# A change to a kernel

A Trainium2 kernel in raw Bass. Each change is traced through the code before it is run; then its result is given, and at the end why.

## The inputs

From the reference program:

~~~python
D_MODEL = 1024
BATCH = 1
SEQ = 256
DEPTH = 1
CHUNK = 64
PLE_DIM = 256
EPS = 1e-6
D_SGU = 1024
SGU_BLOCK = 128
SGU_HEADS = 8
SGU_HEAD_DIM = D_SGU // SGU_HEADS
D_CONV = 1024
CONV_WIDTH = 31
D_POOL = 1024
POOL_WINDOWS = (2, 4, 8, 16)
POOL_GROUPS = len(POOL_WINDOWS)
POOL_GROUP_DIM = D_POOL // POOL_GROUPS
N_BRANCH = 3
D_IN = 2 * D_SGU + 2 * D_CONV + D_POOL + N_BRANCH * D_MODEL
SPLITS = (2 * D_SGU, 2 * D_SGU + 2 * D_CONV, 2 * D_SGU + 2 * D_CONV + D_POOL)
D_FF = -(-8 * D_MODEL // (3 * 256)) * 256
HEAD_DIM = 64
N_HEADS_DIL = 8
N_HEADS_SB = 8
D_DIL = N_HEADS_DIL * HEAD_DIM
D_SB = N_HEADS_SB * HEAD_DIM
D_MIX = D_DIL + D_SB
DILATION_PATTERNS = ((128, 1), (512, 4), (2048, 16))
SB_BLOCK = 128
N_GROUPS = 4
EXPERTS_PER_GROUP = 8
N_EXPERTS = N_GROUPS * EXPERTS_PER_GROUP
TOP_K = 2
D_FF_EXPERT = D_MODEL // 2
MOE_BLOCK = 128
NORM_EPS = 1e-6
_drawn_inputs = setup_inputs
def setup_inputs(seed=0):
    out = dict(first_inputs(seed))
    for name, value in second_inputs(seed + 1).items():
        if name != "x":
            out[name + "_2"] = value
    return out
def setup_inputs(seed=0):
    import zlib
    import numpy as np
    out = dict(_drawn_inputs(seed))
    spreads = {}
    factors = {'g_sgu_v': 3.193,
     'b_sgu_v': 8.0,
     'b_dw': 3.369,
     'b_conv_ln': 6.66,
     'b_ada_2': 3.798,
     'g_mix_2': 8.0,
     'g_dil_out_2': 8.0,
     'g_sb_out_2': 8.0,
     'g_ffn_2': 8.0,
     'g_final_2': 2.873}
    for name, (base, spread) in spreads.items():
        noise = np.random.default_rng([zlib.crc32(name.encode()), seed]).standard_normal(out[name].shape)
        drawn = base * np.exp(spread * noise) if base else spread * noise
        out[name] = __import__('jax').numpy.asarray(drawn.astype(out[name].dtype))
    for name, factor in factors.items():
        out[name] = (out[name] * factor).astype(out[name].dtype)
    return out
~~~

## The kernel

This version passes the check below. Parts that the changes do not touch are left out, as marked.

~~~python
from contextlib import ExitStack
import numpy as np
import concourse.bass as bass
from concourse import mybir
F32 = mybir.dt.float32
F32R = mybir.dt.float32r
ALU = mybir.AluOpType
ACTF = mybir.ActivationFunctionType
AX = mybir.AxisListType.X
T = 256
D = 1024
NFF = 22
NE = 32
EPS = 1e-6
WIN = (2, 4, 8, 16)
# ... lines 16 to 18 left out
def constants():
    p = np.arange(128)
    at, parts, n = {}, [], 0
    def put(name, a):
        nonlocal n
        a = np.asarray(a, np.float32).reshape(128, -1)
        at[name] = (n, a.shape[1])
        parts.append(a)
        n += a.shape[1]
# ... lines 28 to 40 left out
    put("invc", np.tile(np.stack([1.0 / np.minimum(np.arange(1, 17), w) for w in WIN]).reshape(1, -1), (128, 1)))
# ... lines 42 to 44 left out
    put("iota", np.tile(np.arange(32)[None], (128, 1)))
    return np.concatenate(parts, 1), at
class Tok:
    def __init__(self, sem, val):
        self.sem, self.val = sem, val
def flat(waits):
    for w in waits:
# ... lines 52 to 55 left out
class Queue:
    def __init__(self, sem, chained):
        self.sem, self.chained, self.n, self.items, self.last = sem, chained, 0, [], None
    def op(self, fn, *waits):
        if self.chained and self.last:
            waits = (*waits, self.last)
        self.n += 1
        self.last = Tok(self.sem, self.n)
        self.items.append((fn, waits, (self.sem, 1)))
        return self.last
    def quiet(self, fn, *waits):
        self.items.append((fn, waits, None))
    def dma(self, dst, src, sem, *waits):
        self.items.append((lambda e: e.dma_start(dst, src), waits, (sem, 16)))
    def wait(self, *waits):
        self.items.append((None, waits, None))
    def emit(self, eng):
        seen = {}
        for fn, waits, inc in self.items:
            need = {}
            for w in flat(waits):
# ... lines 77 to 87 left out
def program(nc, I, out, const_at):
    with ExitStack() as ctx:
# ... lines 90 to 93 left out
        PE, ACT, DVE, POOL, SP = (Queue(sem("s_" + n), n in ("act", "dve", "pool"))
                                  for n in ("pe", "act", "dve", "pool", "sp"))
        sems = {}
        def dsem(name):
            if name not in sems:
                sems[name] = [sem("d_" + name), 0]
            sems[name][1] += 16
            return sems[name][0]
        def dtok(name):
            return Tok(*sems[name])
        ps = [ctx.enter_context(nc.psum_tensor(f"ps{i}", [128, 512], F32)) for i in range(8)]
        ps_free = [[] for _ in range(8)]
        ps_next = [0]
        ps_held = set()
        def bank():
            i = ps_next[0]
            while i in ps_held:
                i = (i + 1) % 8
            ps_next[0] = (i + 1) % 8
            return i
        base = (nc.sbuf_base + 31) // 32 * 32
        def at(name, off, n, dt=F32, parts=128):
            assert base + 4 * (off + n) <= nc.sbuf_usable_end, (name, off, n)
            return nc.alloc_sbuf_tensor_at(name, [parts, n], dt, offset=base + 4 * off)[:, :]
        def cols(w, a, n):
            return w[:, a:a + n].rearrange("(k p) n -> p k n", p=128)
        def k8(t):
            return t.rearrange("p (k n) -> p k n", k=8)
        O_X, O_RAW, O_SPL, O_XA, O_XB, O_AR = 3456, 5504, 15744, 23936, 28032, 32128
        TOP = 53208
        cst_w = const_at["iota"][0] + const_at["iota"][1]
        CST = at("cst", 0, 2056)
        def c_(name):
            o, n = const_at[name]
            return CST[:, o:o + n]
        ident, ones, mean = c_("ident"), c_("ones"), c_("mean")
        X = at("X", O_X, 2048).rearrange("p (t n) -> p t n", t=2)
# ... lines 131 to 133 left out
        SPH = [at(f"sph{i}", O_SPL + 4096 * i, 2048, F32R) for i in range(2)]
        SPLO = [at(f"spl{i}", O_SPL + 4096 * i + 2048, 2048, F32R) for i in range(2)]
        XAH, XAL = (k8(at(n, O_XA + 2048 * i, 2048, F32R)) for i, n in enumerate(("xah", "xal")))
        XBH, XBL = (k8(at(n, O_XB + 2048 * i, 2048, F32R)) for i, n in enumerate(("xbh", "xbl")))
        XA, XB = (XAH, XAL), (XBH, XBL)
        sm_at = [0]
        def small(n):
            a = sm_at[0]
            sm_at[0] += n
            assert sm_at[0] <= 640
            return SM[:, a:a + n]
        names = [0]
        def ar(off, n, k=None):
            names[0] += 1
            v = at(f"ar{names[0]}", O_AR + off, n)
# ... lines 149 to 232 stand in the diff
        for name, n in (("g_mix_pre", 8), ("b_dw", 8), ("g_conv_ln", 8), ("b_conv_ln", 8), ("s_pool", 8),
                        ("g_ffn_pre", 8), ("c_2", 8), ("g_mix_2", 8), ("g_dil_out_2", 4), ("g_sb_out_2", 4)):
            row_at[name] = r
            ACT.dma(rows[r:r + n, 0:128], I[name][0].rearrange("(a b) -> a b", b=128), dsem("rows"))
            r += n
        NR = r
        wdw = I["w_dw"][0].rearrange("k o (c p) -> (k o c) p", p=128)
        for j in range(2):
            ACT.dma(rows[0:124, 128 + 128 * j:256 + 128 * j], wdw[124 * j:124 * j + 124, :], dsem("rows"))
        def col(name, k):
            a = row_at[name] + k
            return COL[:, a:a + 1]
        def tap(k, c):
# ... lines 246 to 261 stand in the diff
            for tt in range(2):
                w = waits[0][tt] if isinstance(waits[0], list) else waits[0]
                t = ACT.op(lambda e, tt=tt: e.activation(tmp, X[:, tt, :], ACTF.Square, accum_out=ss[:, tt:tt + 1]),
                           w, *waits[1:])
            t = rstd(ss, 1.0 / D, t)
# ... lines 267 to 272 stand in the diff
                b = bank()
                for k in range(k0, k0 + 2):
                    for tt in range(2):
                        o = (k - k0) * 256 + tt * 128
                        t = PE.op(lambda e, b=b, o=o, s=src(tt, k): e.transpose(ps[b][:, o:o + 128], s, ident),
                                  *waits, *ps_free[b])
                if not isinstance(dst, tuple):
                    v = ps[b][:, :].rearrange("p (k n) -> p k n", k=2)
                    if (k0 // 2) % 2:
                        c = DVE.op(lambda e, k0=k0, v=v: e.tensor_copy(dst[:, k0:k0 + 2, :], v), t)
                    else:
                        c = ACT.op(lambda e, k0=k0, v=v: e.activation(dst[:, k0:k0 + 2, :], v, ACTF.Copy), t)
# ... lines 285 to 340 stand in the diff
                    ps[b][:, 0:n], x, w, start=(k == 0), stop=(k == nk - 1)), *waits, *ps_free[b])
# ... lines 342 to 376 stand in the diff
        CVO = ar(8432, 2048, 8)
        U = ar(10480, 2048, 8)
        V = ar(12528, 2048, 2)
        ZP = ar(14576, 8 * 272, 8)
        ZC = ar(16752, 8 * 272, 8)
        TMP = ar(18928, 1024)
        TMP2 = ar(19952, 1024)
        ZB = ar(6144, 8 * 272, 8)
# ... lines 385 to 392 stand in the diff
        ACT.dma(BV, I["b_sgu_v"][0].partition_broadcast(128), dsem("gv"))
        mz = POOL.op(lambda e: e.memset(CV[:, :, 0:30], 0.0))
        mz2 = POOL.op(lambda e: e.memset(ZP[:, :, 0:16], 0.0))
        taps = []
        def conv(n):
            for _ in range(min(n, len(taps))):
                taps.pop(0)()
        def glu_unit(c):
            def glu(b, t):
# ... lines 402 to 409 left out
                for k in range(1, 31):
                    taps.append(lambda k=k: DVE.op(lambda e: e.scalar_tensor_tensor(
                        out=CVO[:, c, :], in0=CV[:, c, k:k + 256], scalar=tap(k, c), in1=CVO[:, c, :],
                        op0=ALU.mult, op1=ALU.add)))
                return [m, s]
            return glu
        glu_free = [None, None]
# ... lines 417 to 429 stand in the diff
            fm_unit(XA, [], lambda b, t, n=n: [ACT.op(lambda e: e.activation(
                U[:, 2 * n:2 * n + 2, :], pair(b), ACTF.Gelu_apprx_tanh), t)])
            conv(10)
        t_u = ACT.last
        st, mv = small(24), small(4)
        for tt in range(2):
# ... lines 436 to 439 left out
        for tt in range(2):
# ... lines 441 to 443 left out
        for tt in range(2):
# ... lines 445 to 501 left out
        ps_free[bm] = [t_cc]
        SQ = ar(12528, 2048, 8)
        t_sq = ACT.op(lambda e: e.activation(SQ, CVO, ACTF.Square), t_cc, t_mix)
        def branch(src, br, waits, between=None):
            for n in range(4):
# ... lines 507 to 517 left out
                t = fm_unit(src, waits, ev)
# ... lines 519 to 523 left out
        def variance():
# ... lines 525 to 532 left out
            for c in range(8):
                a = ACT.op(lambda e, c=c: e.activation(CVO[:, c, :], CVO[:, c, :], ACTF.Silu,
                                                       bias=col("b_conv_ln", c), scale=col("g_conv_ln", c)), t)
# ... lines 536 to 553 left out
        t_pm = []
# ... lines 555 to 566 left out
        u.freed.append(t)
        t_brc = branch(XA, 2, t_pm)
        for n in range(4):
            t_cs[n] = split_operand(CVO[:, 2 * n:2 * n + 2, :], XB, 2 * n, 2, t_cs[n], t_bra)
        branch(XB, 1, t_cs)
        GR = ar(10480, 1024)
# ... lines 573 to 588 stand in the diff
        t_az = POOL.op(lambda e: e.memset(ADA, 0.0), t_end1)
        ACT.dma(ADA[0:1, :], I["b_ada_2"], dsem("ada"), t_az)
        def ada(m):
            u = take()
            for k in range(8):
                a = DVE.op(lambda e, u=u, k=k, m=m: e.scalar_tensor_tensor(
                    out=ADA[:, 256 * m:256 * m + 256], in0=k8(u.raw)[:, k, :], scalar=cond[:, k:k + 1],
# ... lines 596 to 665 stand in the diff
        t_x3 = t_x3[3]
        MC = small(16)
        b = bank()
        for j in range(16):
            t = PE.op(lambda e, j=j, b=b: e.matmul(ps[b][:, j:j + 1], ADA[:, 128 * j:128 * j + 128], ones[:, 0:1],
                                                   start=True, stop=True), t_ada, *ps_free[b])
        t_mcp = t
        t = DVE.op(lambda e, b=b: e.tensor_copy(MC, ps[b][:, 0:16]), t)
        ps_free[b] = [t]
        t_mc = DVE.op(lambda e: e.scalar_tensor_tensor(out=MC[:, 8:16], in0=MC[:, 8:16], scalar=1.0,
                                                       in1=COL[:, row_at["g_mix_2"]:row_at["g_mix_2"] + 8],
                                                       op0=ALU.add, op1=ALU.mult))
        MR = ADA[:, 2048:6144].rearrange("p (k n) -> p k n", k=4)
        QK = [ar(6144 + 1024 * n, 1024, 4) for n in range(4)]
# ... lines 680 to 702 stand in the diff
            t = PE.op(lambda e, b=b, v=v: e.matmul(ps[b][:, :], ones, v, start=True, stop=True), *ps_free[b], t_ada)
            a = ACT.op(lambda e, b=b, v=v: e.activation(v, ps[b][:, :], ACTF.Copy), t)
            ps_free[b] = [a]
        t_mr = a
        t_in = [DVE.last, ACT.last, PE.last]
        t_qk = {}
        def qk(kind, n):
            dst = QK[("qd", "kd", "qs", "ks").index(kind)]
            fm_unit(XB, hts, lambda b, t: [ACT.op(lambda e: e.activation(
                dst[:, 2 * n:2 * n + 2, :], pair(b), ACTF.Copy), t, t_in)])
# ... lines 713 to 723 stand in the diff
        before, upto = c_("before"), c_("upto")
        S = {}
        def sb_scores(g):
            LA, LB = L4[2 * g], L4[2 * g + 1]
            for h in range(4 * g, 4 * g + 4):
                b = bank()
# ... lines 730 to 766 left out
        def values(P, V_, g, waits):
            b0, b1 = bank(), bank()
            for h in range(4):
                hh, o = (4 * g + h) * 64, h * 64
                PE.quiet(lambda e, h=h, o=o, hh=hh: e.matmul(ps[b0][:, o:o + 64], P[:, h, 0:128],
                                                             V_[:, 0, hh:hh + 64], start=True, stop=True),
                         *waits, *ps_free[b0])
# ... lines 774 to 787 left out
        def di_scores(g):
# ... lines 789 to 804 left out
            for h in range(4):
                for tt, o, n in ((0, 0, 128), (1, 128, 256)):
                    a = ACT.op(lambda e, h=h, tt=tt, o=o, n=n: e.activation(
                        LC[:, h, o:o + n], LC[:, h, o:o + n], ACTF.Exp, bias=mx3[:, tt, hg + h:hg + h + 1],
                        scale=0.125), t)
# ... lines 810 to 850 left out
        di_turn(1)
        di_values(1)
        ss = small(4)
        for n, O in enumerate((OD, OS)):
            for tt in range(2):
                t = ACT.op(lambda e, n=n, O=O, tt=tt: e.activation(TMPA[:, 0:512], O[:, tt, :], ACTF.Square,
# ... lines 857 to 869 stand in the diff
        TMPX = at("tmp4", O_XB, 1024)
        TMPY = at("tmp5", O_XB + 1024, 512)
        t_x4 = []
        for j in range(4):
            tt, nn = j // 2, j % 2
            a = DVE.op(lambda e, b=banks[j], nn=nn: e.tensor_tensor(TMPY, ps[b][:, :],
# ... lines 876 to 884 left out
        ACT.dma(GF2, I["g_ffn_2"][0].partition_broadcast(128), dsem("gf2"), t_at, t_atd)
        ACT.dma(GFI, I["g_final_2"].partition_broadcast(128), dsem("gfi"), t_at, t_atd)
        WR = ar(0, 8 * 36, 8)
        ACT.dma(WR[:, :, 0:4], I["w_group_2"][0].rearrange("(k p) n -> p k n", p=128), dsem("wr"), t_ot)
        ACT.dma(WR[:, :, 4:36], I["w_expert_2"][0].rearrange("(k p) n -> p k n", p=128), dsem("wr"), t_ot)
        H2 = at("h2", O_SPL + 6144, 2048).rearrange("p (t n) -> p t n", t=2)
        HT = k8(at("ht", O_XA, 2048))
# ... lines 892 to 898 left out
        def stream(*pieces):
# ... lines 900 to 902 left out
            for view, src in pieces:
                SP.dma(view(SLOT[i]), src, slot_sem[i], slot_free[i])
# ... lines 905 to 909 left out
        for tt in range(2):
            DVE.op(lambda e, tt=tt: e.tensor_tensor(H2[:, tt, :], H2[:, tt, :], GF2, ALU.mult), *th)
            t = DVE.op(lambda e, tt=tt: e.tensor_tensor(H2[:, tt, :], H2[:, tt, :], MR[:, 1, :], ALU.add))
        hts = to_T(lambda tt, k: H2[:, tt, k * 128:k * 128 + 128], HT, 8, None, t)
        RT = at("RT", 3016, 72).rearrange("p (t n) -> p t n", t=2)
        for tt in range(2):
# ... lines 916 to 942 left out
        hot1, hot2, tmp = (small(64).rearrange("p (t g) -> p t g", t=2) for _ in range(3))
# ... lines 944 to 962 left out
        before, ones = c_("before"), c_("ones")
        PE.quiet(lambda e, b=b: e.matmul(ps[b][:, 0:32], before, AS[:, 0, :], start=True, stop=True), t_as,
                 *ps_free[b])
        PE.quiet(lambda e, b=b: e.matmul(ps[b][:, 32:64], ones, AS[:, 0, :], start=True, stop=False))
# ... lines 967 to 970 left out
        ps_free[b] = [t]
# ... lines 972 to 978 left out
        ps_free[b] = [t]
# ... lines 980 to 997 left out
        def gather(g):
# ... lines 999 to 1010 left out
            done = []
# ... lines 1012 to 1051 left out
        def turn(x):
# ... lines 1053 to 1060 left out
            for tt in range(2):
                v = SW[n][:, tt * 512 + (x % 4) * 128:tt * 512 + (x % 4) * 128 + 128]
                t2 = PE.op(lambda e, b=b, v=v, tt=tt: e.transpose(ps[b][:, 128 + 128 * tt:256 + 128 * tt], v, ident),
# ... lines 1064 to 1073 left out
        def down(x):
# ... lines 1075 to 1077 left out
            bb = [bank(), bank()]
# ... lines 1079 to 1128 left out
        for tt in range(2):
# ... lines 1130 to 1132 left out
        for tt in range(2):
            tg = DVE.op(lambda e, tt=tt: e.tensor_tensor(H2[:, tt, :], H2[:, tt, :], GFI, ALU.mult), dtok("gfi"), *t)
        SP.dma(out[0].rearrange("(t p) d -> p t d", p=128), H2, dsem("out"), tg)
        SP.wait(dtok("out"))
        emit_all()
def general(nc, ctx, I, flag, HT, Y, WL, ring, ps, room):
    TMP, HH = room
    names = ("gpe", "gact", "gdve", "dg", "du", "dd")
    s_pe, s_act, s_dve, s_g, s_u, s_d = sems = [ctx.enter_context(nc.semaphore(n)) for n in names]
    G, U = (ring[n].rearrange("p (k n) -> p k n", k=8) for n in (0, 1))
    W = ring[2].rearrange("p (k n) -> p k n", k=4)
    with nc.If(flag > 0):
        with nc.Fori(0, NE) as x:
            with nc.Block() as block:
                @block.sync
                def _(eng):
# ... lines 1149 to 1152 left out
                def _(eng):
# ... lines 1154 to 1169 left out
                def _(eng):
                    for f in range(4):
                        eng.wait_ge(s_pe, f + 1)
                        eng.activation(TMP[:, f * 256:f * 256 + 256], ps[f][:, 0:256], ACTF.Silu).then_inc(s_act, 1)
                @block.vector
                def _(eng):
# ... lines 1176 to 1179 left out
                    for j in range(4):
                        y = Y[:, j // 2, (j % 2) * 512:(j % 2) * 512 + 512]
                        eng.wait_ge(s_pe, 5 + j)
                        eng.scalar_tensor_tensor(out=y, in0=ps[4 + j][:, :], scalar=WL[:, j // 2, bass.ds(x, 1)],
                                                 in1=y, op0=ALU.mult, op1=ALU.add).then_inc(s_dve, 1)
# ... lines 1185 to 1192 left out
def kernel(**inputs):
# ... lines 1194 to 1196 left out
    arrays, I = {}, {}
    for name in _INS:
        a = np.ascontiguousarray(inputs[name])
        arrays[f"in_{name}"] = a
        I[name] = nc.dram_tensor(f"in_{name}", a.shape, mybir.dt.from_np(a.dtype), kind="ExternalInput").ap()
    cst, at = constants()
    arrays["in_cst"] = cst
    I["cst"] = nc.dram_tensor("in_cst", cst.shape, F32, kind="ExternalInput").ap()
# ... lines 1205 to 1208 left out
~~~

## The check

Each version is built for the chip and then run in the instruction-level simulator with its race detector on. The run must end, and the outputs must be finite and agree with the reference within bounds. A version can fail by a data race, a semaphore race, a deadlock, NaN or inf, wrong values, a read of memory that it has not written, or a refusal by the build. The simulator fills memory that was never written with NaN and refuses most reads of bytes that still belong to an earlier tile.

## Change 1, to the kernel above

~~~diff
--- before.py
+++ after.py
@@ -149,84 +149,92 @@
             return v if k is None else v.rearrange("p (k n) -> p k n", k=k)
         raw_sem = [sem(f"d_raw{i}") for i in range(NRAW)]
         raw_n = [0] * NRAW
-        units, loaded, split_at, took, n_split = [], [0], [0], [0], [0]
-        spl_free = [[], []]
-        lo_engines = []
+        units, took, n_split = [], [0], [0]
+        spl_free = [[[], []], [[], []]]
         class Unit:
-            def __init__(self, pieces, split, lo):
-                self.pieces, self.split, self.lo, self.freed = pieces, split, lo, []
-        def plan(pieces, split=True, lo="pool"):
-            units.append(Unit(pieces, split, lo))
-        def load_all():
-            for v, u in enumerate(units):
+            def __init__(self, pieces, half, lo):
+                self.pieces, self.half, self.lo, self.freed = pieces, half, lo, []
+        def by_columns(r, h):
+            return k8(r)[:, :, 128 * h:128 * h + 128]
+        def by_rows(r, h):
+            return r[:, 1024 * h:1024 * h + 1024]
+        def plan(pieces, half=by_columns, lo="pool"):
+            units.append(Unit(pieces, half, lo))
+        def load_all(a, b):
+            for v in range(a, b):
+                u = units[v]
                 i = v % NRAW
                 for view, src in u.pieces:
                     SP.dma(view(RAW[i]), src, raw_sem[i], units[v - NRAW].freed if v >= NRAW else None)
                     raw_n[i] += 16
                 u.raw, u.tok = RAW[i], Tok(raw_sem[i], raw_n[i])
         def do_split(u):
-            if not u.split or hasattr(u, "hi"):
+            if not u.half or hasattr(u, "hi"):
                 return
             i = n_split[0] % 2
             n_split[0] += 1
-            u.i = i
-            u.hi, u.lo_ = SPH[i], SPLO[i]
-            w = u.width
-            a = ACT.op(lambda e: e.activation(u.hi[:, 0:w], u.raw[:, 0:w], ACTF.Copy), u.tok, spl_free[i])
+            u.i, u.hi, u.lo_, u.ready = i, SPH[i], SPLO[i], []
             q = POOL if u.lo == "pool" else DVE
-            u.ready = q.op(lambda e: e.tensor_tensor(u.lo_[:, 0:w], u.raw[:, 0:w], u.hi[:, 0:w], ALU.subtract), a)
-            u.freed.append(u.ready)
+            for h in range(2):
+                H, L, R = u.half(u.hi, h), u.half(u.lo_, h), u.half(u.raw, h)
+                a = ACT.op(lambda e, H=H, R=R: e.activation(H, R, ACTF.Copy), u.tok, spl_free[i][h])
+                u.ready.append(q.op(lambda e, H=H, R=R, L=L: e.tensor_tensor(L, R, H, ALU.subtract), a))
+            u.freed.append(u.ready[1])
         def take():
             v = took[0]
             took[0] += 1
             do_split(units[v])
-            for n in range(v + 1, min(v + 3, len(units))):
-                if units[n].split:
+            for n in range(v + 1, min(v + 4, len(units))):
+                if units[n].half:
                     do_split(units[n])
                     break
             return units[v]
-        def done(u, tok):
-            spl_free[u.i] = [tok]
-        def whole(w, a):
-            plan([(k8, cols(w, a, 256))])
+        def done(u, h, tok):
+            spl_free[u.i][h] = [tok]
+        def whole(w, a, half=by_columns):
+            plan([(k8, cols(w, a, 256))], half)
         def halves(w, a, b):
             plan([(lambda r: k8(r)[:, :, 0:128], cols(w, a, 128)), (lambda r: k8(r)[:, :, 128:256], cols(w, b, 128))])
         w_in, w_ff, w_ada, w2 = I["w_in"][0], I["w_ffn_in"][0], I["w_ada_2"][0], I["w_in_2"][0]
         for c in range(8):
             halves(w_in, 2048 + 128 * c, 3072 + 128 * c)
-        for a in [1024 + 256 * n for n in range(4)] + [256 * n for n in range(4)] + [4096 + 256 * n for n in range(4)]:
+        for n in range(4):
+            whole(w_in, 1024 + 256 * n, by_rows)
+        for a in [256 * n for n in range(4)] + [4096 + 256 * n for n in range(4)]:
             whole(w_in, a)
         for n in range(12):
             whole(w_in, 5120 + 256 * n)
         for n in range(4):
             whole(I["w_sgu_out"][0], 256 * n)
         plan([(lambda r: r.rearrange("p (g k n) -> p g k n", g=4, k=2),
-               I["w_pool"][0].rearrange("g (k p) n -> p g k n", p=128))], split=False)
-        for name in ("w_pool_out", "w_conv_out", "w_out"):
+               I["w_pool"][0].rearrange("g (k p) n -> p g k n", p=128))], None)
+        for name, half in (("w_pool_out", by_columns), ("w_conv_out", by_columns), ("w_out", by_rows)):
             for n in range(4):
-                whole(I[name][0], 256 * n)
+                whole(I[name][0], 256 * n, half)
+        n_ada = 0
         for c in range(NFF):
             halves(w_ff, 128 * c, 2816 + 128 * c)
-            if c < 20 or True:
-                plan([(k8, cols(w_ada, 256 * c, 256))], split=False)
-        for c in range(NFF, 24):
-            plan([(k8, cols(w_ada, 256 * c, 256))], split=False)
+            for _ in range(2 if c in (6, 13) else 1):
+                plan([(k8, cols(w_ada, 256 * n_ada, 256))], None)
+                n_ada += 1
         for c in range(11):
             plan([(lambda r: r.rearrange("p (k n) -> p k n", k=2),
-                   I["w_ffn_out"][0][256 * c:256 * c + 256, :].rearrange("(k p) n -> p k n", p=128))])
-        plan([(lambda r: r.rearrange("p (k n) -> p k n", k=2), I["w_ple"][0].rearrange("(k p) n -> p k n", p=128))])
+                   I["w_ffn_out"][0][256 * c:256 * c + 256, :].rearrange("(k p) n -> p k n", p=128))], by_rows,
+                 "pool" if c % 2 else "dve")
+        plan([(lambda r: r.rearrange("p (k n) -> p k n", k=2), I["w_ple"][0].rearrange("(k p) n -> p k n", p=128))],
+             by_rows)
         for n in range(4):
-            whole(I["w_ple_gate"][0], 256 * n)
-        for a in (1536, 2048, 2560, 0, 512, 1024):
-            whole(w2, a)
-            whole(w2, a + 256)
+            whole(I["w_ple_gate"][0], 256 * n, by_rows)
+        for a, half in ((1536, by_columns), (2048, by_columns), (2560, by_rows),
+                        (0, by_columns), (512, by_columns), (1024, by_rows)):
+            whole(w2, a, half)
+            whole(w2, a + 256, half)
         for n in range(4):
-            whole(I["w_out_2"][0], 256 * n)
-        for v, u in enumerate(units):
-            u.width = 2048
-            u.lo = "dve" if v > 20 and v % 2 else "pool"
-        SP.dma(X, I["x"][0].rearrange("(t p) d -> p t d", p=128), dsem("x"))
-        SP.dma(CST[:, 0:cst_w], I["cst"], dsem("cst"))
+            whole(I["w_out_2"][0], 256 * n, by_rows)
+        SP.dma(CST[:, 0:128], I["cst"][:, 0:128], dsem("idn"))
+        SP.dma(CST[:, cst_w - 64:cst_w], I["cst"][:, cst_w - 64:cst_w], dsem("idn"))
+        for tt in range(2):
+            SP.dma(X[:, tt, :], I["x"][0, tt * 128:tt * 128 + 128, :], dsem("x"))
         rows = ar(10472, 384)
         row_at = {}
         r = 0
@@ -246,16 +254,20 @@
             a = NR + k * 8 + c
             return COL[:, a:a + 1]
         bank()
-        cst, rws = dtok("cst"), dtok("rows")
+        idn, rws = dtok("idn"), dtok("rows")
+        load_all(0, 2)
         SP.wait(rws)
-        load_all()
-        PE.quiet(lambda e: e.transpose(ps[0][:, 0:NR], rows[0:NR, 0:128], ident[0:NR, 0:NR]), cst, rws)
+        load_all(2, 5)
+        SP.dma(CST[:, 128:cst_w - 64], I["cst"][:, 128:cst_w - 64], dsem("cst"))
+        cst = dtok("cst")
+        load_all(5, len(units))
+        PE.quiet(lambda e: e.transpose(ps[0][:, 0:NR], rows[0:NR, 0:128], ident[0:NR, 0:NR]), idn, rws)
         PE.quiet(lambda e: e.transpose(ps[0][:, NR:NR + 124], rows[0:124, 128:256], ident[0:124, 0:124]))
         t = PE.op(lambda e: e.transpose(ps[0][:, NR + 124:NR + 248], rows[0:124, 256:384], ident[0:124, 0:124]))
         t_col = DVE.op(lambda e: e.tensor_copy(COL[:, 0:NR + 248], ps[0][:, 0:NR + 248]), t)
         ps_free[0] = [t_col]
         def rstd(ss, scale, *waits):
-            t = ACT.op(lambda e: e.activation(ss, ss, ACTF.Sqrt, bias=c_("eps"), scale=scale), cst, *waits)
+            t = ACT.op(lambda e: e.activation(ss, ss, ACTF.Sqrt, bias=c_("eps"), scale=scale), idn, *waits)
             return DVE.op(lambda e: e.reciprocal(ss, ss), t)
         def norm_scaled(dst, tmp, *waits):
             ss = small(2)
@@ -267,6 +279,40 @@
             a = ACT.op(lambda e: e.activation(dst[:, 1, :], X[:, 1, :], ACTF.Copy, scale=ss[:, 1:2]), t)
             t = DVE.op(lambda e: e.tensor_scalar(dst[:, 0, :], X[:, 0, :], ss[:, 0:1], None, ALU.mult), *waits[1:])
             return [a, t]
+        def scale_of(ss, scale, dg, *waits):
+            t = rstd(ss, scale, *waits)
+            return DVE.op(lambda e: e.tensor_scalar(dg, ident, ss, None, ALU.mult), t)
+        def norm_T(dg, tmp, dst, evac, xw, free, put=None):
+            ss = small(2)
+            banks = [bank() for _ in range(4)]
+            for tt in range(2):
+                t = ACT.op(lambda e, tt=tt: e.activation(tmp[:, 0:1024], X[:, tt, :], ACTF.Square,
+                                                         accum_out=ss[:, tt:tt + 1]), xw[tt], free)
+                t = scale_of(ss[:, tt:tt + 1], 1.0 / D, dg[:, 128 * tt:128 * tt + 128], t)
+                for k in range(8):
+                    o = (k % 2) * 256 + tt * 128
+                    p = PE.op(lambda e, b=banks[k // 2], o=o, k=k, tt=tt: e.matmul(
+                        ps[b][:, o:o + 128], X[:, tt, k * 128:k * 128 + 128], dg[:, 128 * tt:128 * tt + 128],
+                        start=True, stop=True), t, *ps_free[banks[k // 2]])
+            return [put(banks[n], 2 * n, p) if put else out_T(banks[n], dst, 2 * n, evac, p) for n in range(4)]
+        def out_T(b, dst, k0, evac, t):
+            hi, lo = dst
+            vs = [(k, ps[b][:, (k - k0) * 256:(k - k0) * 256 + 256], evac(k) if evac else None)
+                  for k in range(k0, k0 + 2)]
+            for k, v, s in vs:
+                if s is None:
+                    a = ACT.op(lambda e, h=hi[:, k, :], v=v: e.activation(h, v, ACTF.Copy), t)
+                else:
+                    a = ACT.op(lambda e, h=hi[:, k, :], v=v, s=s: e.activation(h, v, ACTF.Copy, scale=s), t, t_col)
+            for k, v, s in vs:
+                h, l = hi[:, k, :], lo[:, k, :]
+                if s is None:
+                    d = DVE.op(lambda e, h=h, l=l, v=v: e.tensor_tensor(l, v, h, ALU.subtract), a)
+                else:
+                    d = DVE.op(lambda e, h=h, l=l, v=v, s=s: e.scalar_tensor_tensor(
+                        out=l, in0=v, scalar=s, in1=h, op0=ALU.mult, op1=ALU.subtract), a)
+            ps_free[b] = [d]
+            return d
         def to_T(src, dst, nk, evac, *waits):
             toks = []
             for k0 in range(0, nk, 2):
@@ -285,56 +331,61 @@
                     ps_free[b] = [c]
                     toks.append(c)
                     continue
-                hi, lo = dst
-                vs = [(k, ps[b][:, (k - k0) * 256:(k - k0) * 256 + 256], evac(k) if evac else None)
-                      for k in range(k0, k0 + 2)]
-                for k, v, s in vs:
-                    if s is None:
-                        a = ACT.op(lambda e, h=hi[:, k, :], v=v: e.activation(h, v, ACTF.Copy), t)
-                    else:
-                        a = ACT.op(lambda e, h=hi[:, k, :], v=v, s=s: e.activation(h, v, ACTF.Copy, scale=s), t)
-                for k, v, s in vs:
-                    h, l = hi[:, k, :], lo[:, k, :]
-                    if s is None:
-                        d = DVE.op(lambda e, h=h, l=l, v=v: e.tensor_tensor(l, v, h, ALU.subtract), a)
-                    else:
-                        d = DVE.op(lambda e, h=h, l=l, v=v, s=s: e.scalar_tensor_tensor(
-                            out=l, in0=v, scalar=s, in1=h, op0=ALU.mult, op1=ALU.subtract), a)
-                ps_free[b] = [d]
-                toks.append(d)
+                toks.append(out_T(b, dst, k0, evac, t))
             return toks
         def split_operand(src, dst, k0, n, wait, *free):
             hi, lo = dst
             a = ACT.op(lambda e: e.activation(hi[:, k0:k0 + n, :], src, ACTF.Copy), wait, *free)
             return DVE.op(lambda e: e.tensor_tensor(lo[:, k0:k0 + n, :], src, hi[:, k0:k0 + n, :], ALU.subtract), a)
-        def products(out_ap, pairs, waits, start=True, stop=True):
+        def products(out_ap, pairs, waits, start=True, stop=True, each=None):
             n = len(pairs)
             for i, ((sh, sl), (mh, ml)) in enumerate(pairs):
                 first, last = start and i == 0, stop and i == n - 1
-                PE.quiet(lambda e, a=sh, b=mh, f=first: e.matmul(out_ap, a, b, start=f, stop=False), *waits)
+                PE.quiet(lambda e, a=sh, b=mh, f=first: e.matmul(out_ap, a, b, start=f, stop=False), *waits,
+                         each[i] if each else None)
                 PE.quiet(lambda e, a=sh, b=ml: e.matmul(out_ap, a, b, start=False, stop=False))
                 t = PE.op(lambda e, a=sl, b=mh, l=last: e.matmul(out_ap, a, b, start=False, stop=l))
             return t
-        def fm_unit(xT, waits, on_bank, nk=8):
+        def fm_unit(xT, xw, on_bank):
             u = take()
             H, L = k8(u.hi), k8(u.lo_)
             b = bank()
             for h in range(2):
                 t = products(ps[b][:, h * 256:h * 256 + 256],
                              [((H[:, k, h * 128:h * 128 + 128], L[:, k, h * 128:h * 128 + 128]),
-                               (xT[0][:, k, :], xT[1][:, k, :])) for k in range(nk)],
-                             [u.ready, *waits, *ps_free[b]])
-            done(u, t)
+                               (xT[0][:, k, :], xT[1][:, k, :])) for k in range(8)],
+                             [u.ready[h], *ps_free[b]], each=[xw[k // 2] for k in range(8)] if xw else None)
+                done(u, h, t)
             ps_free[b] = on_bank(b, t)
             return t
-        def tm_unit(xT, waits, outs, u=None, nk=8):
+        def tm_unit(xT, xw, outs, waits):
+            u = take()
             H, L = k8(u.hi), k8(u.lo_)
-            for tt in range(2):
-                c = slice(tt * 128, tt * 128 + 128)
-                t = products(outs[tt], [((xT[0][:, k, c], xT[1][:, k, c]), (H[:, k, :], L[:, k, :]))
-                                        for k in range(nk)], [u.ready, *waits])
-            done(u, t)
-            return t
+            ts = []
+            for h in range(2):
+                ks = range(4 * h, 4 * h + 4)
+                for tt in range(2):
+                    c = slice(tt * 128, tt * 128 + 128)
+                    t = products(outs[tt], [((xT[0][:, k, c], xT[1][:, k, c]), (H[:, k, :], L[:, k, :]))
+                                            for k in ks], [u.ready[h], *waits], h == 0, h == 1,
+                                 [xw[k // 2] for k in ks] if xw else None)
+                    ts.append(t)
+                done(u, h, t)
+            return ts[2:]
+        def tm_pair(xT, xw):
+            bb = [bank(), bank()]
+            return bb, tm_unit(xT, xw, [ps[b][:, 0:256] for b in bb], [*ps_free[bb[0]], *ps_free[bb[1]]])
+        def wide(xT, outs, waits, first, last):
+            u = take()
+            H, L = (v.rearrange("p (k n) -> p k n", k=2) for v in (u.hi, u.lo_))
+            ts = [None] * 4
+            for k in range(2):
+                for j in range(4):
+                    cc, cn = slice((j // 2) * 128, (j // 2) * 128 + 128), slice((j % 2) * 512, (j % 2) * 512 + 512)
+                    ts[j] = products(ps[outs[j]][:, :], [((xT[0][:, k, cc], xT[1][:, k, cc]), (H[:, k, cn], L[:, k, cn]))],
+                                     [u.ready[k], waits, *ps_free[outs[j]]], first and k == 0, last and k == 1)
+                done(u, k, ts[3])
+            return ts
         def plain(xT, W, nk, tt, b, n, *waits):
             for k in range(nk):
                 t = PE.op(lambda e, x=xT[:, k, tt * 128:tt * 128 + 128], w=W[:, k, :], k=k: e.matmul(
@@ -342,35 +393,33 @@
             return t
         def pair(b):
             return ps[b][:, :].rearrange("p (k n) -> p k n", k=2)
-        def token_major(xT, waits):
+        def token_major(xT, xw):
             banks, toks = [bank() for _ in range(4)], [None] * 4
             for n in range(4):
-                u = take()
                 nn, h = n // 2, n % 2
                 outs = [ps[banks[tt * 2 + nn]][:, h * 256:h * 256 + 256] for tt in range(2)]
-                t = tm_unit(xT, [*waits, *ps_free[banks[nn]], *ps_free[banks[2 + nn]]], outs, u)
-                toks[nn] = toks[2 + nn] = t
+                toks[nn], toks[2 + nn] = tm_unit(xT, xw, outs, [*ps_free[banks[nn]], *ps_free[banks[2 + nn]]])
             return banks, toks
         def post_norm(banks, toks, grow, gtok, tmp):
             ss4, ss = small(4), small(2)
-            for j in range(4):
-                t = ACT.op(lambda e, j=j: e.activation(tmp[:, 0:512], ps[banks[j]][:, :], ACTF.Square,
-                                                       accum_out=ss4[:, j:j + 1]), toks[j], DVE.last)
-            v = ss4.rearrange("p (t n) -> p t n", n=2)
-            t = DVE.op(lambda e: e.tensor_tensor(ss, v[:, :, 0], v[:, :, 1], ALU.add), t)
-            t = rstd(ss, 1.0 / D, t)
-            out_ = []
-            for j in range(4):
-                tt, nn = j // 2, j % 2
-                a = DVE.op(lambda e, j=j, tt=tt, nn=nn: e.scalar_tensor_tensor(
-                    out=tmp[:, 512:1024], in0=ps[banks[j]][:, :], scalar=ss[:, tt:tt + 1],
-                    in1=grow[:, nn * 512:nn * 512 + 512], op0=ALU.mult, op1=ALU.mult), gtok)
-                ps_free[banks[j]] = [a]
-                t = DVE.op(lambda e, tt=tt, nn=nn: e.tensor_tensor(
-                    X[:, tt, nn * 512:nn * 512 + 512], X[:, tt, nn * 512:nn * 512 + 512],
-                    tmp[:, 512:1024], ALU.add))
-                if nn:
-                    out_.append(t)
+            out_, free = [], DVE.last
+            for tt in range(2):
+                for j in (2 * tt, 2 * tt + 1):
+                    t = ACT.op(lambda e, j=j: e.activation(tmp[:, 0:512], ps[banks[j]][:, :], ACTF.Square,
+                                                           accum_out=ss4[:, j:j + 1]), toks[j], free)
+                s1 = ss[:, tt:tt + 1]
+                t = DVE.op(lambda e, tt=tt, s1=s1: e.tensor_tensor(s1, ss4[:, 2 * tt:2 * tt + 1],
+                                                                   ss4[:, 2 * tt + 1:2 * tt + 2], ALU.add), t)
+                t = rstd(s1, 1.0 / D, t)
+                for nn in range(2):
+                    j, c = 2 * tt + nn, slice(nn * 512, nn * 512 + 512)
+                    a = DVE.op(lambda e, j=j, s1=s1, c=c: e.scalar_tensor_tensor(
+                        out=tmp[:, 512:1024], in0=ps[banks[j]][:, :], scalar=s1, in1=grow[:, c],
+                        op0=ALU.mult, op1=ALU.mult), gtok, t)
+                    ps_free[banks[j]] = [a]
+                    t = DVE.op(lambda e, tt=tt, c=c: e.tensor_tensor(X[:, tt, c], X[:, tt, c], tmp[:, 512:1024],
+                                                                     ALU.add))
+                out_.append(t)
             return out_
         G = ar(0, 6144, 24)
         CV = ar(6144, 8 * 286, 8)
@@ -385,8 +434,7 @@
         GV, BV = ar(16752, 1024), ar(17776, 1024)
         WS, WST = ar(0, 1024), ar(1024, 1024)
         BSR = ar(2048, 1024)
-        t = norm_scaled(V, TMP, dtok("x"), t_col)
-        hts = to_T(lambda tt, k: V[:, tt, k * 128:k * 128 + 128], XA, 8, lambda k: col("g_mix_pre", k), *t)
+        hts = norm_T(V[:, 0, :], TMP, XA, lambda k: col("g_mix_pre", k), [dtok("x")] * 2, None)
         ACT.dma(WS.rearrange("p (h j) -> p h j", h=8), I["w_sgu_s"][0].rearrange("h i j -> i h j"), dsem("ws"))
         ACT.dma(BSR[0:1, :], I["b_sgu_s"].rearrange("a h i -> a (h i)"), dsem("ws"))
         ACT.dma(GV, I["g_sgu_v"][0].partition_broadcast(128), dsem("gv"))
@@ -417,13 +465,13 @@
         for c in range(8):
             fm_unit(XA, hts, glu_unit(c))
             conv(11)
+        for q in (PE, DVE, ACT, POOL):
+            q.wait(cst)
         for n in range(4):
-            b = bank()
-            u = take()
-            t = tm_unit(XA, ps_free[b], [ps[b][:, 0:256], ps[b][:, 256:512]], u)
-            a = ACT.op(lambda e, n=n, b=b: e.activation(V[:, :, n * 256:n * 256 + 256], pair(b),
-                                                        ACTF.Gelu_apprx_tanh), t)
-            ps_free[b] = [a]
+            bb, ts = tm_pair(XA, hts)
+            for tt in range(2):
+                ps_free[bb[tt]] = [ACT.op(lambda e, n=n, b=bb[tt], tt=tt: e.activation(
+                    V[:, tt, n * 256:n * 256 + 256], ps[b][:, 0:256], ACTF.Gelu_apprx_tanh), ts[tt])]
             conv(10)
         t_v = ACT.last
         for n in range(4):
@@ -573,16 +621,13 @@
         ACT.dma(GR, I["g_mix_post"][0].partition_broadcast(128), dsem("gmp"), t_bra)
         banks, toks = token_major(XA, merged)
         t_x1 = post_norm(banks, toks, GR, dtok("gmp"), TMP)
-        XS = V
-        t = norm_scaled(XS, TMP2, t_x1, t_pm[3])
-        hts = to_T(lambda tt, k: XS[:, tt, k * 128:k * 128 + 128], XB, 8, lambda k: col("g_ffn_pre", k), *t)
+        hts = norm_T(V[:, 0, :], TMP2, XB, lambda k: col("g_ffn_pre", k), t_x1, t_pm[3])
         t_end1 = [PE.last, DVE.last, ACT.last]
         ADA = ar(0, 6144)
-        FF = ar(6144, NFF * 256, NFF)
-        GR2 = ar(11776, 1024)
-        FS = [tuple(at(f"fs{n}{p}", O_AR + 12800 + 1024 * n + 512 * p, 512, F32R).rearrange("p (k n) -> p k n", k=2)
-                    for p in range(2)) for n in range(2)]
-        TMPF = ar(14848, 1024)
+        GR2 = ar(17408, 1024)
+        FF = [at(f"ff{p}", O_AR + 6144 + 5632 * p, NFF * 256, F32R).rearrange("p (k n) -> p k n", k=NFF)
+              for p in range(2)]
+        TMPF = ar(18432, 1024)
         ACT.dma(GR2, I["g_ffn_post"][0].partition_broadcast(128), dsem("gfp"), t_end1)
         cond = small(8)
         t_c = ACT.op(lambda e: e.activation(cond, COL[:, row_at["c_2"]:row_at["c_2"] + 8], ACTF.Silu))
@@ -596,70 +641,48 @@
                     in1=ADA[:, 256 * m:256 * m + 256], op0=ALU.mult, op1=ALU.add), u.tok, t_c, dtok("ada"))
             u.freed.append(a)
             return a
-        sil = [None, None]
+        sil, t_ff = [None, None], []
+        n_ada = 0
         for c in range(NFF):
             def ffg(b, t, c=c):
                 h = (c % 2) * 512
                 s = ACT.op(lambda e: e.activation(TMPF[:, h:h + 256], ps[b][:, 0:256], ACTF.Silu), t, sil[c % 2],
                            t_end1)
-                m = DVE.op(lambda e: e.tensor_tensor(FF[:, c, :], ps[b][:, 256:512], TMPF[:, h:h + 256],
-                                                     ALU.mult), s)
-                sil[c % 2] = m
+                m = DVE.op(lambda e: e.tensor_tensor(TMPF[:, h + 256:h + 512], ps[b][:, 256:512],
+                                                     TMPF[:, h:h + 256], ALU.mult), s)
+                a = ACT.op(lambda e: e.activation(FF[0][:, c, :], TMPF[:, h + 256:h + 512], ACTF.Copy), m)
+                sil[c % 2] = DVE.op(lambda e: e.tensor_tensor(FF[1][:, c, :], TMPF[:, h + 256:h + 512],
+                                                              FF[0][:, c, :], ALU.subtract), a)
+                t_ff.append(sil[c % 2])
                 return [m, s]
             fm_unit(XB, hts, ffg)
-            ada(c)
-        ada(22)
-        t_ada = ada(23)
-        fs_free = [None, None]
+            for _ in range(2 if c in (6, 13) else 1):
+                t_ada = ada(n_ada)
+                n_ada += 1
         banks = [bank() for _ in range(4)]
-        fs_tok = {}
-        def split_ff(c):
-            fs_tok[c] = split_operand(FF[:, 2 * c:2 * c + 2, :], FS[c % 2], 0, 2, sil[1], fs_free[c % 2])
-        split_ff(0)
         for c in range(11):
-            if c < 10:
-                split_ff(c + 1)
-            u = take()
-            H, L = (v.rearrange("p (k n) -> p k n", k=2) for v in (u.hi, u.lo_))
-            fh, fl = FS[c % 2]
-            for j in range(4):
-                tt, nn = j // 2, j % 2
-                cc, cn = slice(tt * 128, tt * 128 + 128), slice(nn * 512, nn * 512 + 512)
-                toks[j] = products(ps[banks[j]][:, :], [((fh[:, k, cc], fl[:, k, cc]), (H[:, k, cn], L[:, k, cn]))
-                                                        for k in range(2)],
-                                   [u.ready, fs_tok[c], *ps_free[banks[j]]], c == 0, c == 10)
-            done(u, PE.last)
-            fs_free[c % 2] = PE.last
+            toks = wide([f[:, 2 * c:2 * c + 2, :] for f in FF], banks, t_ff[2 * c + 1], c == 0, c == 10)
         t_x2 = post_norm(banks, toks, GR2, dtok("gfp"), TMPF)
-        PR = ar(15872, 512, 2)
+        PR = ar(19456, 512, 2)
+        PT = tuple(at(f"pt{p}", O_AR + 19968 + 512 * p, 512, F32R).rearrange("p (k n) -> p k n", k=2)
+                   for p in range(2))
         ACT.dma(PR, I["p"][0, 0].rearrange("(t p) d -> p t d", p=128), dsem("p"), t_end1)
-        t_ffd = PE.last
-        pts = to_T(lambda tt, k: PR[:, tt, k * 128:k * 128 + 128], FS[0], 2, None, dtok("p"), t_ffd)
+        pts = to_T(lambda tt, k: PR[:, tt, k * 128:k * 128 + 128], PT, 2, None, dtok("p"), t_end1)
         h2 = to_T(lambda tt, k: X[:, tt, k * 128:k * 128 + 128], XA, 8, None, *t_x2)
-        u = take()
-        H, L = (v.rearrange("p (k n) -> p k n", k=2) for v in (u.hi, u.lo_))
         b2 = [bank() for _ in range(4)]
-        for j in range(4):
-            tt, nn = j // 2, j % 2
-            cc, cn = slice(tt * 128, tt * 128 + 128), slice(nn * 512, nn * 512 + 512)
-            t2 = products(ps[b2[j]][:, :], [((FS[0][0][:, k, cc], FS[0][1][:, k, cc]), (H[:, k, cn], L[:, k, cn]))
-                                            for k in range(2)], [u.ready, *pts, *ps_free[b2[j]]])
-        done(u, t2)
+        t2 = wide(PT, b2, pts, True, True)[3]
         t_x3 = []
         for n in range(4):
-            u = take()
-            b = bank()
-            t = tm_unit(XA, [*h2, *ps_free[b]], [ps[b][:, 0:256], ps[b][:, 256:512]], u)
+            bb, ts = tm_pair(XA, h2)
             h = (n % 2) * 512
-            a = ACT.op(lambda e, b=b, h=h: e.activation(TMPF[:, h:h + 512], ps[b][:, :], ACTF.Sigmoid), t,
-                       t_x3[n - 2] if n > 1 else t_x2[1])
-            ps_free[b] = [a]
             for tt in range(2):
-                bb = b2[tt * 2 + n // 2]
-                v = TMPF[:, h + tt * 256:h + tt * 256 + 256]
-                a = DVE.op(lambda e, v=v, bb=bb, n=n: e.tensor_tensor(
-                    v, v, ps[bb][:, (n % 2) * 256:(n % 2) * 256 + 256], ALU.mult), a, t2)
-                ps_free[bb] = [a]
+                v, b, w = TMPF[:, h + tt * 256:h + tt * 256 + 256], bb[tt], b2[tt * 2 + n // 2]
+                a = ACT.op(lambda e, b=b, v=v: e.activation(v, ps[b][:, 0:256], ACTF.Sigmoid), ts[tt],
+                           t_x3[n - 2] if n > 1 else t_x2[1])
+                ps_free[b] = [a]
+                a = DVE.op(lambda e, v=v, w=w, n=n: e.tensor_tensor(
+                    v, v, ps[w][:, (n % 2) * 256:(n % 2) * 256 + 256], ALU.mult), a, t2)
+                ps_free[w] = [a]
                 t = DVE.op(lambda e, v=v, tt=tt, n=n: e.tensor_tensor(
                     X[:, tt, n * 256:n * 256 + 256], X[:, tt, n * 256:n * 256 + 256], v, ALU.add))
             t_x3.append(t)
@@ -680,23 +703,16 @@
         VV = [ar(10240 + 1024 * n, 1024, 2) for n in range(2)]
         TMPA = ar(12288, 1024)
         L4 = [ar(13312 + 1536 * n, 1536, 4) for n in range(4)]
-        XS = ar(13312, 2048, 2)
+        DG = ar(13312, 256)
         HF = ar(15360, 2048, 8)
         OD, OS = ar(0, 1024, 2), ar(1024, 1024, 2)
-        t = norm_scaled(XS, TMPA, t_x3, PE.last, DVE.last)
-        hts = []
-        for k0 in range(0, 8, 2):
-            b = bank()
-            for k in range(k0, k0 + 2):
-                for tt in range(2):
-                    o = (k - k0) * 256 + tt * 128
-                    p = PE.op(lambda e, b=b, o=o, s=XS[:, tt, k * 128:k * 128 + 128]: e.transpose(
-                        ps[b][:, o:o + 128], s, ident), *t, *ps_free[b])
+        def modulated(b, k0, p):
             for k in range(k0, k0 + 2):
                 a = DVE.op(lambda e, k=k, v=ps[b][:, (k - k0) * 256:(k - k0) * 256 + 256]: e.tensor_scalar(
                     HF[:, k, :], v, MC[:, 8 + k:9 + k], MC[:, k:k + 1], ALU.mult, ALU.add), p)
             ps_free[b] = [a]
-            hts.append(split_operand(HF[:, k0:k0 + 2, :], XB, k0, 2, a))
+            return split_operand(HF[:, k0:k0 + 2, :], XB, k0, 2, a)
+        hts = norm_T(DG, TMPA, None, None, [t_x3] * 2, [PE.last, DVE.last], modulated)
         for j in range(8):
             b = bank()
             v = ADA[:, 2048 + 512 * j:2560 + 512 * j]
@@ -713,11 +729,10 @@
             t_qk[kind, n] = ACT.last
         def vv(kind, n):
             dst = VV[("vd", "vs").index(kind)]
-            b = bank()
-            u = take()
-            t = tm_unit(XB, [*hts, *ps_free[b]], [ps[b][:, 0:256], ps[b][:, 256:512]], u)
-            ps_free[b] = [ACT.op(lambda e: e.activation(dst[:, :, 256 * n:256 * n + 256], pair(b), ACTF.Copy), t,
-                                 t_in)]
+            bb, ts = tm_pair(XB, hts)
+            for tt in range(2):
+                ps_free[bb[tt]] = [ACT.op(lambda e, b=bb[tt], tt=tt: e.activation(
+                    dst[:, tt, 256 * n:256 * n + 256], ps[b][:, 0:256], ACTF.Copy), ts[tt], t_in)]
             t_qk[kind, n] = ACT.last
         def head(n, h):
             return QK[n][64 * (h % 2):64 * (h % 2) + 64, h // 2, :]
@@ -857,13 +872,20 @@
                                                                    accum_out=ss[:, 2 * n + tt:2 * n + tt + 1]),
                            DVE.last)
         t = rstd(ss, 1.0 / 512, t)
-        for n, O in enumerate((OD, OS)):
-            for tt in range(2):
-                t = DVE.op(lambda e, n=n, O=O, tt=tt: e.tensor_scalar(O[:, tt, :], O[:, tt, :],
-                                                                      ss[:, 2 * n + tt:2 * n + tt + 1], None, ALU.mult))
-        t_at, t_atd = PE.last, DVE.last
-        mts = to_T(lambda tt, k: (OD if k < 4 else OS)[:, tt, (k % 4) * 128:(k % 4) * 128 + 128], XA, 8,
-                   lambda k: col("g_dil_out_2", k) if k < 4 else col("g_sb_out_2", k - 4), t)
+        DGA = ar(8192, 512, 4)
+        t = DVE.op(lambda e: e.tensor_tensor(DGA, ident.unsqueeze(1).broadcast_to((128, 4, 128)),
+                                             ss.unsqueeze(2).broadcast_to((128, 4, 128)), ALU.mult), t)
+        t_at, t_atd = PE.last, t
+        mts = []
+        for k0 in range(0, 8, 2):
+            b = bank()
+            for k in range(k0, k0 + 2):
+                for tt in range(2):
+                    o = (k - k0) * 256 + tt * 128
+                    p = PE.op(lambda e, b=b, o=o, s=(OD if k < 4 else OS)[:, tt, (k % 4) * 128:(k % 4) * 128 + 128],
+                              d=DGA[:, 2 * (k // 4) + tt, :]: e.matmul(ps[b][:, o:o + 128], s, d, start=True,
+                                                                       stop=True), t, *ps_free[b])
+            mts.append(out_T(b, XA, k0, lambda k: col("g_dil_out_2", k) if k < 4 else col("g_sb_out_2", k - 4), p))
         t_ot = PE.last
         banks, toks = token_major(XA, mts)
         t_w2o = PE.last
~~~

### Trace

1. Hunks in the diff's order.
   - Units gain a `half` view, a list `u.ready` of two tokens and `spl_free[i][h]`. `load_all(a, b)` loads a range.
   - Constants arrive in parts under `idn` and `cst`. X arrives in two DMAs.
   - `norm_T`, `scale_of` and `out_T` replace scaling plus transposes by matmuls against a diagonal.
   - `products` gains `each`. `fm_unit` and `tm_unit` work by half. `tm_pair` takes two banks, `wide` takes four.
   - `post_norm` runs per token tile. The V loop uses `tm_pair`.
   - FF becomes two F32R tiles, and GR2, TMPF, PR and PT move.
   - The FFN output and PLE use `wide`, and the PLE gate loop uses `tm_pair`.
   - DG, `modulated`, `vv` and DGA finish the list.

2. Loading. `dsem("idn")` is called twice, so `idn` is 32. `x` is likewise 32, and `dtok("x")` is read after both calls. `rstd` waits on `idn` for `c_("eps")`. Whether eps lies in columns 0:128 or in the last 64 depends on left-out lines. The remaining constants are covered by `for q in (PE, DVE, ACT, POOL): q.wait(cst)`. SP issues the `cst` DMA after `load_all(2, 5)` and waits only on `rws`, an ACT-issued load, so no cycle shows there.

3. Splitting. Unit 0 goes to slot 0 and unit 1 to slot 1 at the first `take`. At `take` of unit 1, unit 2 goes to slot 0 and waits on `spl_free[0][h]`, set by `done(u, h, t)` of unit 0, which was already recorded. `u.freed.append(u.ready[1])` also covers half 0, because POOL and DVE are chained. With doubled ada units at c = 6 and 13, the next splittable unit is v+3, inside `range(v + 1, min(v + 4, len(units)))`. The ada count is 22 + 2 = 24. This closes.

4. `norm_T`. The square waits on `xw[tt]`, `rstd` on ACT follows, and DVE writes dg. PE waits on that token before reading X and dg, so X is ordered through it. Every matmul is a complete group (`start=True, stop=True`), so clearing a bank's bits loses no accumulation. Both operands are plain F32. `t_col` is added to the ACT evacuation, and DVE is chained after it. The second call's dg in V is written after `t_pm[3]`, and FF[1] overwrites it only behind `t_end1`.

5. Could `tm_unit` clear its own open sums? Its order is h0/tt0, h0/tt1, h1/tt0, h1/tt1, so two groups are open together. The Trainium skill's PSUM page says a second starting matmul in one bank and quadrant clears the first group's bits. `tm_pair` gives each tt its own bank. `token_major` uses `banks[nn]` and `banks[2 + nn]`, again distinct. `wide` has one whole bank per j. The sums survive.

6. FFN space. FF covers 6144 to 17408, GR2 reaches 18432, TMPF 19456, PR 19968 and PT 20992. The arena holds 53208 - 32128 = 21080 words, 84,320 bytes per partition, and PT ends at 83,968 bytes. PR and PT overlap the old TMP and TMP2, whose last ACT use is inside `t_end1`. In `ffg`, TMPF's lower part is rewritten behind `sil[c % 2]`, the final subtraction, which also covers the upper part's readers. `t_ff[2 * c + 1]` covers both FF columns.

7. PLE banks. `b2 = [bank() for _ in range(4)]` takes, say, i to i+3, and `wide(PT, b2, pts, True, True)` fills them. These results stay live until the gate loop reads `ps[w]` with `w = b2[tt * 2 + n // 2]`. Nothing in this printed stretch adds b2 to `ps_held`. Does the new two-bank demand still fit beside them?
   - n = 0: bb = i+4, i+5. w = b2[0], b2[2], columns 0:256.
   - n = 1: bb = i+6, i+7. w = b2[0], b2[2], columns 256:512.
   - n = 2: `bank()` wraps, so bb = i, i+1 = b2[0], b2[1]. w = b2[1], b2[3].
   - n = 3: bb = b2[2], b2[3]. w = b2[1], b2[3].
   The removed code took one bank per n, four in all, and never wrapped. Any bank held from earlier would only bring the wrap forward.

8. Is b2[1] protected at n = 2? `tm_pair` passes `*ps_free[bb[1]]`. `ps_free[w] = [a]` has run only for b2[0] and b2[2] by then. `ps_free[b2[1]]` is still the list from before the `wide` call, which waits for none of the PLE readers. PE therefore writes `ps[b2[1]][:, 0:256]` with a starting matmul while the PLE product there is unread.

9. What orders the two sides? For tt = 0, ACT waits on `ts[0]`, the end of h1/tt0. DVE then reads `ps[w]` = b2[1], columns 0:256, waiting on `a, t2`. PE goes on after h1/tt0 with the twelve h1/tt1 matmuls into exactly those columns, with no wait on that DVE read. DVE has no wait on `ts[1]` there either. Write and read of one bank, all quadrants, are unordered. The skill's PSUM page names a TensorE write with a VectorE read of one bank and quadrant as a collision.

10. Values are damaged as well: DVE would multiply by gate pre-activations instead of the PLE product, since the h0/tt1 start overwrote it before `ts[0]`. n = 3 repeats this with b2[3] for tt = 1. There the read waits on `ts[1]`, so columns 0:256 are settled, and the read of 256:512 sees data left alone. For n = 2, tt = 1 the read of b2[3] precedes n = 3's writes in intent, but `ps_free[b2[3]]` is set by that read before n = 3's `tm_pair`, so it is ordered.

11. Correction to step 10: n = 3 writes b2[3] after only the n = 2 reader. Its tt = 1 read is of columns 256:512, which hold the second PLE half, so n = 3 loses no values. The damage is at n = 2, tt = 0.

12. Remaining places. The third `norm_T` starts behind `[PE.last, DVE.last]`, so DG and TMPA over FF[1] are safe. `modulated` takes no bank. `vv` evacuates each bank at once and records both tokens. DGA overlies QK[2] at 8192, and its attention readers are in left-out lines. `broadcast_to` operands on DVE are SBUF reads of shape (128, 4, 128). `merged` and the branch waits are built in left-out lines, and `xw[k // 2]` needs four entries.

13. Weighing. The gate loop's reuse of b2[1] is fixed by the bank rotation on every schedule. It gives an unordered PE write against a DVE read of the same PSUM bytes, and wrong X values after it. With the race detector on, the race is met first and the wrong values rank second. The forecast is a data race at n = 2 of the PLE gate loop.

Verdict before the run: it fails with a data race (chance of passing: 4 in 100).

### Result

The version failed with a data race.

~~~text
RaceCondition: Single-core race (core 0)
WRITE(sph0_58) without proper synchronization with prior op READ(sph0_58) which is Pool instruction #105, but this WRITE is only synchronized with Pool instructions through #104.
Prior Instruction I-885 :  PL TensorTensor wait:S[s_pool]>=99 out=[dt.float32r@spl0_60_set+1024:[[2048, 128], [1, 1024]]] in=[dt.float32@raw2_55_set+1024:[[2048, 128], [1, 1024]], dt.float32r@sph0_58_set+1024:[[2048, 128], [1, 1024]]] op=AluOpType.subtract  update:S[s_pool]++1
Current Instruction I-1702 : ACT Activation wait:S[s_act]>=180 out=[dt.float32r@sph0_58_set:[[2048, 128], [256, 8], [1, 128]]] in=[dt.float32@raw4_57_set:[[2048, 128], [256, 8], [1, 128]], 0, 1, 0] func=ActivationFunctionType.Copy  update:S[s_act]++1
~~~

## Trying a fix

The current instruction is an ACT copy into `sph0`, half 0 by columns, from `raw4`: 128 of every 256 words, k 0 to 7. The prior read is Pool #105, rows half 1 (words 1024 to 2047), from `raw2`. By the plan they fit units 49 and 47, if NRAW is 5, as the raw area suggests. `spl_free[i][h]` assumes that a slot's halves stay the same bytes; after `w_out` they change. `done(u, 0, tok)` of the rows unit waited on `ready[0]` only, Pool #104. On a changed view both halves must wait for the old half-1 token. Curing `do_split` covers every view change and keeps half waits elsewhere. Separately, steps 7 to 9 found the overwrite of `b2[1]`; holding `b2` until the gate loop ends cures that.

~~~diff
--- before.py
+++ after.py
@@ -152,4 +152,5 @@
         units, took, n_split = [], [0], [0]
         spl_free = [[[], []], [[], []]]
+        spl_half = [None, None]
         class Unit:
             def __init__(self, pieces, half, lo):
@@ -175,8 +176,10 @@
             n_split[0] += 1
             u.i, u.hi, u.lo_, u.ready = i, SPH[i], SPLO[i], []
+            same = spl_half[i] in (None, u.half)
+            spl_half[i] = u.half
             q = POOL if u.lo == "pool" else DVE
             for h in range(2):
                 H, L, R = u.half(u.hi, h), u.half(u.lo_, h), u.half(u.raw, h)
-                a = ACT.op(lambda e, H=H, R=R: e.activation(H, R, ACTF.Copy), u.tok, spl_free[i][h])
+                a = ACT.op(lambda e, H=H, R=R: e.activation(H, R, ACTF.Copy), u.tok, spl_free[i][h if same else 1])
                 u.ready.append(q.op(lambda e, H=H, R=R, L=L: e.tensor_tensor(L, R, H, ALU.subtract), a))
             u.freed.append(u.ready[1])
@@ -671,4 +674,5 @@
         h2 = to_T(lambda tt, k: X[:, tt, k * 128:k * 128 + 128], XA, 8, None, *t_x2)
         b2 = [bank() for _ in range(4)]
+        ps_held.update(b2)
         t2 = wide(PT, b2, pts, True, True)[3]
         t_x3 = []
@@ -687,4 +691,5 @@
                     X[:, tt, n * 256:n * 256 + 256], X[:, tt, n * 256:n * 256 + 256], v, ALU.add))
             t_x3.append(t)
+        ps_held.difference_update(b2)
         t_x3 = t_x3[3]
         MC = small(16)
~~~

The half-1 token comes after all PE reads of the old unit and after both `ready` tokens, so it orders Pool #105 too. It is recorded before the next split into that slot, so no cycle arises. Holding four banks leaves four for `tm_pair`, provided left-out code holds none then. The main risk is a hidden race in the moved tiles, such as GR2 over ZC or DGA, whose neighbours are left out. Chance of passing: 77 in 100.

The patched version passed the check.

The run shows that the reported race is gone and that the check meets no other fault; the patched version was not run on a chip. The patch cures: it adds real waits and a real hold on banks. It gives up the wait by half at each change of view, where the bytes need it, and banks in the gate loop; equal views keep their waits by half. The run did not test the `ps_held` hunk alone, so the need for it rests on the code, not on a message. `raw2` and `raw4` as units 47 and 49 rests on NRAW, a left-out line; the raw area of 15744 - 5504 = 10240 words holds five tiles of 2048, and the message numbers `raw4_57` directly before `sph0_58`, which both fit NRAW = 5.

## Why change 1 failed

The deciding rule, from the code and message: a wait must cover every reader of the overlapped bytes. Before the change, one `spl_free[i] = [tok]`, taken after the whole unit, protected the slot. Per the skill's overview page, engines run in parallel and order only through semaphores. On a chip the order would be left to timing, so wrong values are possible; the run does not show them. For `b2`: a bank stays out of rotation until its last reader is recorded.

The trace in hindsight. Right outcome by a wrong cause. Step 13 decided it, putting the first race "at n = 2 of the PLE gate loop"; the reported one is earlier, at what is likely the `w_out` to `w_ff` handover.

Step 3 is false in "This closes": it tested units 0 to 2, all `by_columns`, and never a change of view.

Step 10 is false in "n = 3 repeats this"; step 11 corrects it, since n = 3 reads columns 256:512 while PE writes 0:256.

The second fault, in steps 7 to 9, follows from the bank rotation; the run stopped at the earlier race and did not report it. The patched version does not have it: `ps_held.update(b2)` keeps those four banks out until `ps_held.difference_update(b2)`.

Step 2 left the place of eps open; the message does not settle it.

To carry over. When a buffer's free token is split per half and units cut halves by different views, intersect the new half's bytes with both old halves at each change of view, especially where no evacuation separates the units.
